# A change to a kernel

A Trainium2 kernel in Tile. Each change is traced through the code before it is run; then its result is given, and at the end why.

## The inputs

From the reference program:

~~~python
D_MODEL = 2048
BATCH = 1
SEQ = 256
DEPTH = 2
N_EVEN = (DEPTH + 1) // 2
N_ODD = DEPTH // 2
A_HEAD_DIM = 64
A_HEADS = D_MODEL // 128
A_KV_HEADS = A_HEADS // 8
A_WIDTH = A_HEADS * A_HEAD_DIM
A_KV_WIDTH = A_KV_HEADS * A_HEAD_DIM
WINDOW = 128
A_BLOCK = 128
ROPE_THETA = 10000.0
B_HEAD_DIM = 128
B_HEADS = (D_MODEL // 2) // B_HEAD_DIM
B_WIDTH = B_HEADS * B_HEAD_DIM
B_CHUNK = 16
LB_FLOOR = 1e-30
C_HEAD_DIM = 128
C_HEADS = D_MODEL // C_HEAD_DIM
C_WIDTH = C_HEADS * C_HEAD_DIM
C_BLOCK = 128
EVEN_SPLITS = [A_WIDTH, A_KV_WIDTH, A_KV_WIDTH, A_WIDTH, B_WIDTH, B_WIDTH, B_WIDTH, B_WIDTH]
EVEN_IN = sum(EVEN_SPLITS)
EVEN_MIX = A_WIDTH + B_WIDTH
ODD_IN = 4 * C_WIDTH
EPS = 1e-6
HEAD_DIM = 128
N_HEADS = D_MODEL // HEAD_DIM
BRANCH_WIDTH = N_HEADS * HEAD_DIM
DSWA_PATTERNS = ((128, 1), (512, 4), (2048, 16))
N_GROUPS = 3
DSWA_QBLOCK = 128
MOBA_BLOCK = 256
MOBA_TOPK = 3
MOBA_QCHUNK = 16
N_MIXERS = 2
N_A = (DEPTH + 1) // 2
N_B = DEPTH // 2
NEG = -1e30
def setup_inputs(seed=0):
    out = dict(first_inputs(seed))
    for name, value in second_inputs(seed + 1).items():
        if name != "x":
            out[name + "_2"] = value
    return out
def setup_inputs(seed=0):
    import zlib
    import numpy as np
    out = dict(_drawn_inputs(seed))
    spreads = {}
    factors = {'ln_even': 4.323,
     'q_norm_a': 8.0,
     'k_norm_a': 8.0,
     'sinks_a': 8.0,
     'g_norm_b': 6.285,
     'ln_odd': 5.235,
     'norm_w_2': 8.0,
     'mod_b_2': 5.685,
     'final_norm_w_2': 2.843}
    for name, (base, spread) in spreads.items():
        noise = np.random.default_rng([zlib.crc32(name.encode()), seed]).standard_normal(out[name].shape)
        drawn = base * np.exp(spread * noise) if base else spread * noise
        out[name] = __import__('jax').numpy.asarray(drawn.astype(out[name].dtype))
    for name, factor in factors.items():
        out[name] = (out[name] * factor).astype(out[name].dtype)
    return out
~~~

## The kernel

This version passes the check below. Parts that the changes do not touch are left out, as marked.

~~~python
from collections import deque
from contextlib import ExitStack
import numpy as np
import concourse.bass as bass
import concourse.tile as tile
from concourse import mybir
from concourse._compat import with_exitstack
F32 = mybir.dt.float32
F32R = mybir.dt.float32r
I32 = mybir.dt.int32
AF = mybir.ActivationFunctionType
ALU = mybir.AluOpType
AX = mybir.AxisListType
D = 2048
NT = 256
NKC = 16
EPS = 1e-6
NEG = -1e30
RAW_B, HI_B, LO_B = 4, 5, 4
PAGE_B, T2_B = 9, 10
C_ID, C_ONE, C_NONE, C_NU, C_LT, C_LE, C_LET, C_GTT, C_COS, C_SIN = (
    0, 128, 256, 384, 512, 640, 768, 896, 1024, 1088)
C_W = 1152
L_W = 1536
def _consts():
    i = np.arange(128)
    cp = np.zeros((128, C_W), np.float32)
    cp[:, C_ID:C_ID + 128] = np.eye(128)
    cp[:, C_ONE:C_ONE + 128] = 1.0
    cp[:, C_NONE:C_NONE + 128] = -1.0
    cp[:, C_NU:C_NU + 128] = -(i[:, None] > i[None, :]).astype(np.float32)
    cp[:, C_LT:C_LT + 128] = i[:, None] < i[None, :]
    cp[:, C_LE:C_LE + 128] = i[None, :] <= i[:, None]
    cp[:, C_LET:C_LET + 128] = i[:, None] <= i[None, :]
    cp[:, C_GTT:C_GTT + 128] = i[:, None] > i[None, :]
    half = 32
    inv = (1.0 / (np.float32(10000.0) ** (np.arange(half, dtype=np.float32) / np.float32(half))))
    ang = np.arange(NT, dtype=np.float32)[:, None] * inv.astype(np.float32)[None, :]
    cos = np.cos(ang).astype(np.float32).reshape(2, 128, half).transpose(1, 0, 2)
    sin = np.sin(ang).astype(np.float32).reshape(2, 128, half).transpose(1, 0, 2)
    cp[:, C_COS:C_COS + 64] = cos.reshape(128, 64)
    cp[:, C_SIN:C_SIN + 64] = sin.reshape(128, 64)
    ce = np.zeros((128, L_W), np.float32)
    for l in range(7):
        m = 1 << l
        same = (i[:, None] // (2 * m)) == (i[None, :] // (2 * m))
# ... lines 47 to 50 left out
    dist = t[:, None] - t[None, :]
    for g, ok in enumerate([(dist >= 0) & (dist <= 128), (dist >= 0) & (dist % 4 == 0),
                            (dist >= 0) & (dist % 16 == 0), dist >= 0]):
        dm = np.where(ok, dist, 1e33).astype(np.float32)
        cd[:, g * 384:g * 384 + 128] = dm[:128, :128]
        cd[:, g * 384 + 128:g * 384 + 384] = dm[128:, :]
    return cp, ce, cd
class Act:
    def __init__(self):
        self.hi = [None] * 4
        self.lo = [None] * 4
class Chunk:
    def __init__(self, w, c0, n, mode="x", bm=False, done=None, done_b=None, kind="in"):
        self.w, self.c0, self.n, self.mode, self.bm = w, c0, n, mode, bm
        self.done, self.done_b, self.kind = done, done_b, kind
        self.ps = None
        self.pieces = []
        self.started = set()
class Raw:
    def __init__(self, kind, src, k, n):
        self.kind, self.src, self.k, self.n = kind, src, k, n
        self.t = None
        self.left = 0
class Piece:
    def __init__(self, raw, k0, nk, n, kc0):
        self.raw, self.k0, self.nk, self.n, self.kc0 = raw, k0, nk, n, kc0
        self.hi = self.lo = None
class ModUnit:
    def __init__(self, raw, part, col, kg, j):
        self.raw, self.part, self.col, self.kg, self.j = raw, part, col, kg, j
@with_exitstack
def two_stacks_kernel(ctx: ExitStack, tc: tile.TileContext, A, out, layers="EODM"):
    nc = tc.nc
    V, S, G, PE = nc.vector, nc.scalar, nc.gpsimd, nc.tensor
    P = lambda **k: ctx.enter_context(tc.tile_pool(**k))
    p_c = P(name="c", bufs=1)
    p_act = P(name="act", bufs=12)
    p_raw = P(name="raw", bufs=RAW_B)
    p_hi = P(name="whi", bufs=HI_B)
    p_lo = P(name="wlo", bufs=LO_B)
    p_pg = P(name="pg", bufs=PAGE_B)
    p_t2 = P(name="t2", bufs=T2_B)
    p_sm = P(name="sm", bufs=40)
    p_ps = P(name="ps", bufs=2, space=bass.MemoryType.PSUM)
    p_pb = P(name="pb", bufs=4, space=bass.MemoryType.PSUM)
    p_dr = P(name="dr", bufs=1, space=bass.MemoryType.DRAM)
    def page(n="pg"):
        return p_pg.tile([128, 1024], F32, tag="pg", name=n)
    def t2(n="t2"):
        return p_t2.tile([128, 512], F32, tag="t2", name=n)
    def sm(n="sm"):
        return p_sm.tile([128, 16], F32, tag="sm", name=n)
    def bank(n="bk"):
        return p_pb.tile([128, 512], F32, tag="b", name=n)
    def act32r(n):
        return p_act.tile([128, 4, 256], F32R, tag="a", name=n)
    def mm(o, l, r, start=True, stop=True, **k):
        PE.matmul(o, l, r, start=start, stop=stop, skip_group_check=True, **k)
    def tr(o, i):
        PE.transpose(o, i, ident)
    def act(o, i, f, **k):
        S.activation(o, i, f, **k)
    def tt(o, a, b, op):
        V.tensor_tensor(o, a, b, op=op)
    def ts(o, a, s1, s2, op0, op1=None):
        if op1 is None:
            V.tensor_scalar(o, a, s1, None, op0=op0)
        else:
            V.tensor_scalar(o, a, s1, s2, op0=op0, op1=op1)
    def stt(o, a, s, b, op0, op1):
        V.scalar_tensor_tensor(o, a, s, b, op0=op0, op1=op1)
    MUL, ADD, SUB, MAX, MIN = ALU.mult, ALU.add, ALU.subtract, ALU.max, ALU.min
    x = p_c.tile([128, 2, D], F32, name="x")
    cp = p_c.tile([128, C_W], F32, name="cp")
    mh = p_c.tile([128, 16], F32, name="mh")
    cs = p_c.tile([128, 16], F32, name="cs")
    x1 = p_c.tile([1, 128], F32, name="x1")
    ident = cp[:, C_ID:C_ID + 128]
    ones = cp[:, C_ONE:C_ONE + 128]
    pri, bg = deque(), deque()
    width = [2]
    def adv(g):
        try:
            next(g)
            return True
        except StopIteration:
            return False
    def pump(npri=1):
        for _ in range(npri):
            if pri and not adv(pri[0]):
                pri.popleft()
        for g in list(bg)[:width[0]]:
            if not adv(g):
                bg.remove(g)
    def flush_pri():
        while pri:
            if not adv(pri[0]):
                pri.popleft()
    def flush_until(cond, what):
        n = 0
        while not cond():
            pump()
            n += 1
            assert n < 4000, what
# ... lines 155 to 159 left out
    def dma_ahead(most=RAW_B):
        while raws and live_raw[0] < most:
            r = raws.popleft()
            r.t = p_raw.tile([128, 2048], F32, tag="r", name="raw")
            nc.sync.dma_start(r.t.rearrange("p (k n) -> p k n", n=r.n), r.src)
            live_raw[0] += 1
    def raw_done(r):
        r.left -= 1
        if r.left == 0:
            live_raw[0] -= 1
    def split_hi():
        while hi_ptr and n_hi[0] < HI_B and hi_ptr[0].raw.t is not None:
            p = hi_ptr.popleft()
            p.hi = p_hi.tile([128, 1024], F32R, tag="h", name="whi")
            act(p.hi, p.raw.t[:, p.k0 * p.n:(p.k0 + p.nk) * p.n], AF.Copy)
            n_hi[0] += 1
    def split_lo(maxmod=2):
        nm = 0
        while units:
            u = units[0]
            if u.raw.t is None:
                return
            if isinstance(u, ModUnit):
                if nm >= maxmod:
                    return
                nm += 1
                mod_unit(u)
            else:
                if n_lo[0] >= LO_B or u.hi is None:
                    return
                u.lo = p_lo.tile([128, 1024], F32R, tag="l", name="wlo")
                V.tensor_sub(u.lo, u.raw.t[:, u.k0 * u.n:(u.k0 + u.nk) * u.n], u.hi.bitcast(F32))
                n_lo[0] += 1
            units.popleft()
            raw_done(u.raw)
            dma_ahead()
    def ahead():
        split_hi()
        split_lo()
        dma_ahead()
        split_hi()
    def release(p):
        p.hi = p.lo = None
        n_hi[0] -= 1
        n_lo[0] -= 1
# ... lines 205 to 207 left out
    def mod_unit(u):
        key = (u.part, u.col)
        src = u.raw.t[:, u.j * 512:(u.j + 1) * 512]
        kc = u.kg * 4 + u.j
        if kc == 0:
            mod_acc[key] = t2("macc")
            ts(mod_acc[key], src, cs[:, 0:1], None, MUL)
        else:
            stt(mod_acc[key], src, cs[:, kc:kc + 1], mod_acc[key], MUL, ADD)
        if kc == NKC - 1:
            bg.appendleft(mod_fin(key))
    def mod_fin(key):
# ... lines 220 to 226 left out
        bk = bank("mb")
# ... lines 228 to 231 left out
        if col == 3:
# ... lines 233 to 243 left out
            dr = p_dr.tile([D], F32, name=f"mod{i}{p}")
            G.dma_start(dr.rearrange("(a b) -> a b", b=128), r[0:16, 0:128])
            mod_row[part] = dr
    def mod_units(parts):
# ... lines 248 to 258 left out
        return us
    def silu_gen(ps, dst, after=None):
        a = dst
        act(a, ps, AF.Abs)
        yield
        act(a, a, AF.Exp, scale=-1.0)
        yield
        act(a, a, AF.Ln, bias=1.0)
        yield
        stt(a, ps, 0.0, a, MIN, SUB)
        yield
        act(a, a, AF.Exp)
        yield
        tt(a, a, ps, MUL)
        if after is not None:
            after()
    def silu2_gen(ps, dst):
        act(dst, ps, AF.Tanh, scale=0.5)
        yield
        stt(dst, dst, 1.0, ps, ADD, MUL)
    class Norm:
        def __init__(self, s_src, sh_src=None):
            self.s_src, self.sh_src = s_src, sh_src
            self.ss = None
            self.xs = [None] * 4
            self.sb = {}
            self.idx = [0, 0]
            self.h = {}
            self.r = {}
            self.sh = None
            self.ht = Act()
        def prefetch(self, c0, n):
            t = t2("sb")
            G.dma_start(t[:, 0:n], self.s_src()[c0:c0 + n].partition_broadcast(128))
            self.sb[c0] = t
        def load_shift(self):
            if self.sh_src is not None:
                self.sh = [page("sh"), page("sh")]
                for k in range(2):
                    G.dma_start(self.sh[k], self.sh_src()[k * 1024:(k + 1) * 1024].partition_broadcast(128))
        def chunk(self, c0, n, bs, last=True):
# ... lines 300 to 303 left out
            if self.xs[q] is None:
                self.xs[q] = p_act.tile([128, 2, 512], F32, tag="a", name="xs")
# ... lines 306 to 312 left out
            if len(bs) == 2:
                tt(self.xs[q][:, :, o:o + n], x[:, :, c0:c0 + n],
                   sb[:, None, 0:n].to_broadcast([128, 2, n]), MUL)
            else:
                b = bs[0]
                tt(self.xs[q][:, b, o:o + n], x[:, b, c0:c0 + n], sb[:, 0:n], MUL)
        def rstd(self, b):
            r = sm("rstd")
            V.tensor_reduce(r[:, 0:1], self.ss[:, b * 8:b * 8 + 8], axis=AX.X, op=ADD)
            ts(r[:, 0:1], r[:, 0:1], 1.0 / D, EPS, MUL, ADD)
            G.tensor_tensor(r[:, 1:2], r[:, 0:1], mh[:, 0:1], op=ALU.pow)
            self.r[b] = r[:, 1:2]
        def hq(self, b):
            self.h[b] = [page("h"), page("h")]
            for q in range(4):
                o = self.h[b][q // 2][:, (q % 2) * 512:(q % 2) * 512 + 512]
                if self.sh is not None:
                    stt(o, self.xs[q][:, b, :], self.r[b],
                        self.sh[q // 2][:, (q % 2) * 512:(q % 2) * 512 + 512], MUL, ADD)
                else:
                    ts(o, self.xs[q][:, b, :], self.r[b], None, MUL)
        def T(self, b, q, ht):
            if ht.hi[q] is None:
                ht.hi[q] = act32r("hhi")
                ht.lo[q] = act32r("hlo")
            src = self.h[b][q // 2]
            bk = bank("hT")
            for j in range(4):
                c = (q % 2) * 512 + j * 128
                tr(bk[:, j * 128:(j + 1) * 128], src[:, c:c + 128])
            bv = bk.rearrange("p (k t) -> p k t", k=4)
            hi = ht.hi[q][:, :, b * 128:(b + 1) * 128]
            act(hi, bv, AF.Copy)
            V.tensor_sub(ht.lo[q][:, :, b * 128:(b + 1) * 128], bv, hi.bitcast(F32))
    yt = [Act()]
    def yT_gen(pg, q, gate=None):
        Y = yt[0]
# ... lines 350 to 352 left out
        yield
        yv = pg.rearrange("p (b f) -> p b f", b=2)
        Y.hi[q] = hi = act32r("yhi")
        lo = act32r("ylo")
        for k2 in range(2):
            bk = bank("yT")
            for k in range(2):
                for b in range(2):
                    kc = k2 * 2 + k
                    tr(bk[:, (k * 2 + b) * 128:(k * 2 + b + 1) * 128], yv[:, b, kc * 128:(kc + 1) * 128])
            bv = bk.rearrange("p (k t) -> p k t", k=2)
            act(hi[:, k2 * 2:k2 * 2 + 2, :], bv, AF.Copy)
            V.tensor_sub(lo[:, k2 * 2:k2 * 2 + 2, :], bv, hi[:, k2 * 2:k2 * 2 + 2, :].bitcast(F32))
            yield
        Y.lo[q] = lo
    def v3(ps):
        return ps.rearrange("p (b f) -> p b f", b=2)
    def ev_T(ps, scale, dst):
        t = page("qk")
        act(t, ps, AF.Copy, scale=scale)
        tv = t.rearrange("p (b f) -> p b f", b=2)
        yield
        o = page("qkT")
        for k2 in range(2):
            bk = bank("qkT")
            for k in range(2):
                for b in range(2):
                    hh = k2 * 2 + k
                    tr(bk[:, (k * 2 + b) * 128:(k * 2 + b + 1) * 128], tv[:, b, hh * 128:(hh + 1) * 128])
            if k2 == 0:
                act(o[:, 0:512], bk, AF.Copy)
            else:
                V.tensor_copy(o[:, 512:1024], bk)
            yield
        dst.append(o.rearrange("p (h t) -> p h t", h=4))
    def ev_copy(ps, dst):
        t = page("v")
        act(t, ps, AF.Copy)
        dst.append(t.rearrange("p (b f) -> p b f", b=2))
        yield
    def ev_silu(ps, dst):
        t = page("sg")
        yield from silu_gen(ps, t)
        dst.append(t.rearrange("p (b f) -> p b f", b=2))
    def ev_silu2(ps, dst):
        t = page("sg")
        yield from silu2_gen(ps, t)
        dst.append(t.rearrange("p (b f) -> p b f", b=2))
    def layer_E():
        cl = p_c.tile([128, L_W], F32, tag="cl", name="cl")
        nc.sync.dma_start(cl, A["const_e"])
        W = A["w_in_even"][0]
        tb = p_pg.tile([128, 1024], F32, tag="pg", name="ropetab")
        ms = p_t2.tile([128, 512], F32, tag="t2", name="emisc")
        gn = ms[:, 0:128]
        qw, kw = ms[:, 128:192], ms[:, 192:256]
# ... lines 409 to 420 left out
        G.dma_start(lbt, A["lower_bounds"][0].rearrange("(h p) -> p h", p=128))
        cos = cp[:, C_COS:C_COS + 64].rearrange("p (b f) -> p b f", b=2)
        sin = cp[:, C_SIN:C_SIN + 64].rearrange("p (b f) -> p b f", b=2)
        tabs = []
        def prepare():
            for k, (w, sc) in enumerate([(qw, 0.125), (kw, 1.0)]):
                Ct = tb[:, k * 256:k * 256 + 128].rearrange("p (b f) -> p b f", b=2)
                St = tb[:, k * 256 + 128:k * 256 + 256].rearrange("p (b f) -> p b f", b=2)
                w1 = w[:, None, 0:32].to_broadcast([128, 2, 32])
                w2 = w[:, None, 32:64].to_broadcast([128, 2, 32])
                stt(Ct[:, :, 0:32], cos, sc, w1, MUL, MUL)
                stt(Ct[:, :, 32:64], cos, sc, w2, MUL, MUL)
                stt(St[:, :, 0:32], sin, -sc, w2, MUL, MUL)
                stt(St[:, :, 32:64], sin, sc, w1, MUL, MUL)
                tabs.append((Ct, St))
            tt(lb, lbt, lbt, SUB)
# ... lines 437 to 439 left out
            tt(lb, lb, lb, SUB)
            ts(col1, lb, -1.0, 1.0, MUL, ADD)
            ts(colA, lb, 1e-30, None, MAX)
            tt(colk, lb, colA, SUB)
            act(colC, col1, AF.Ln)
            act(colA, colA, AF.Ln, scale=float(2.0 ** 60))
            ts(colA, colA, float(60 * np.log(2.0)), None, SUB)
            tt(colCA, colC, colA, SUB)
        st = {}
        def rope(src, H, tab, outp):
            Ct, St = tab
            n = H * 64
            s4 = src.rearrange("p b (h d) -> p b h d", d=64)
            sq = page("sq")
            sv = sq[:, 0:2 * n].rearrange("p (b n) -> p b n", b=2)
            act(sv, src, AF.Square)
            yield
            r = sm("rq")
# ... lines 458 to 516 left out
        def ev_g(ps, c):
            t = page("ag")
            yield from silu_gen(ps, t)
            while st["ny", c] < 4:
                yield
            y = st.pop(("y", c)).rearrange("p b f -> p (b f)")
            tt(y, y, t, MUL)
            bg.appendleft(yT_gen(y, c, gate=late))
# ... lines 525 to 607 left out
        def ev_bq(ps, hf):
            t = page("bq")
            yield from silu_gen(ps, t)
            st["bq", hf] = t
            bg.append(levels(hf))
        def ev_bi(ps, hf):
            t = page("bi")
            act(t, ps, AF.Copy)
            st["bi", hf] = t.rearrange("p (b f) -> p b f", b=2)
            yield
        def ev_bg(ps, hf):
            t = page("bg")
            yield from silu_gen(ps, t)
            t4 = t.rearrange("p (g d) -> p g d", d=128)
            tt(t4, t4, gn[:, None, :].to_broadcast([128, 8, 128]), MUL)
            st["bg", hf] = t.rearrange("p (b f) -> p b f", b=2)
        def levels(hf):
# ... lines 625 to 639 left out
            def expo(l):
                m = 1 << l
                E = page("E")
                act(vw(E, m)[:, :, 1, :], vw(Pp, m)[:, :, 1, :], AF.Exp)
                act(vw(E, m)[:, :, 0, :], vw(Sp, m)[:, :, 0, :], AF.Exp)
                return E
            def factors(l, E):
                m = 1 << l
                vE, vP, vS = vw(E, m), vw(Pp, m), vw(Sp, m)
                if l < 7:
                    nb = 512 // m
                    tt(vS[:, :, 0, :], vS[:, :, 0, :], vP[:, :, 1, m - 1:m].to_broadcast([128, nb, m]), ADD)
                    tt(vP[:, :, 1, :], vP[:, :, 1, :], vP[:, :, 0, m - 1:m].to_broadcast([128, nb, m]), ADD)
                tt(vE[:, :, 1, :], vE[:, :, 1, :], vw(q, m)[:, :, 1, :], MUL)
                tt(vE[:, :, 0, :], vE[:, :, 0, :], vw(k, m)[:, :, 0, :], MUL)
# ... lines 655 to 670 left out
            E = expo(0)
# ... lines 672 to 674 left out
            for l in range(1, 8):
# ... lines 676 to 679 left out
                E = En
                yield
            del En
            yield
            products(7, E)
            del E, Sp, Pp, q, k
            while ("bi", hf) not in st:
                yield
# ... lines 688 to 690 left out
            for b in range(2):
                bk = bank("oB")
                for h in range(4):
                    w = slice(h * 128, (h + 1) * 128)
                    mm(bk[:, w], Ad[b][:, w], v[:, b, w], stop=(b == 0))
                    if b == 1:
                        mm(bk[:, w], Ax[:, w], v[:, 0, w], start=False)
                o = t2("oB")
                act(o, bk, AF.Copy)
                os_.append(o)
            yield
            r = sm("rB")
            for b in range(2):
                sq = t2("sqB")
                act(sq, os_[b], AF.Square)
                V.tensor_reduce(r[:, b * 4:b * 4 + 4], h4(sq), axis=AX.X, op=ADD)
            ts(r[:, 0:8], r[:, 0:8], 1.0 / 128, EPS, MUL, ADD)
            r2 = sm("rB2")
            G.tensor_tensor(r2[:, 0:8], r[:, 0:8], mh[:, 0:8], op=ALU.pow)
            while ("bg", hf) not in st:
                yield
            yield
            sg = st.pop(("bg", hf))
            y = page("yb")
            yv = y.rearrange("p (b f) -> p b f", b=2)
            for b in range(2):
                tt(h4(os_[b]), h4(os_[b]), r2[:, b * 4:b * 4 + 4, None].to_broadcast([128, 4, 128]), MUL)
                tt(yv[:, b, :], os_[b], sg[:, b, :], MUL)
            bg.appendleft(yT_gen(y, 2 + hf, gate=None))
            yield
        ch = []
        c = lambda c0, n, f, mode="x", bm=False: ch.append(Chunk(W, c0, n, mode, bm, done=f))
        c(1024, 256, lambda ps: pri.append(ev_kv(ps)), bm=True)
        for k in range(2):
            c(3328 + 512 * k, 512, lambda ps, k=k: pri.append(ev_f(ps, k)), "w")
            c(2304 + 512 * k, 512, lambda ps, k=k: pri.append(ev_bq(ps, k)), "w")
            c(4352 + 512 * k, 512, lambda ps, k=k: pri.append(ev_bi(ps, k)))
            c(5376 + 512 * k, 512, lambda ps, k=k: pri.append(ev_bg(ps, k)))
        for k in range(2):
            c(512 * k, 512, lambda ps, k=k: pri.append(ev_q(ps, k)))
        for k in range(2):
            c(1280 + 512 * k, 512, lambda ps, k=k: pri.append(ev_g(ps, k)))
        return ch, None
    def layer_O():
        W = A["w_in_odd"][0]
        def head(st, h):
            qT, kT, v, sg, y = st["q"][0], st["k"][0], st["v"][0], st["g"], st["y"]
            z = bank("z")
            mm(z[:, 0:256], kT[:, h, 0:128], qT[:, h, :])
            mm(z[:, 256:384], kT[:, h, 128:256], qT[:, h, 128:256])
            a = t2("oa")[:, 0:384]
            z = z[:, 0:384]
            act(a, z, AF.Abs)
            act(a, a, AF.Exp, scale=-1.0)
            act(a, a, AF.Ln, bias=1.0)
            yield
            nl = t2("onl")[:, 0:384]
            ls = t2("ols")[:, 0:384]
            stt(nl, z, 0.0, a, MAX, ADD)
            stt(ls, z, 0.0, a, MIN, SUB)
            dg = lambda t: t.rearrange("p (a b) -> p a b", b=128)[:, 0:3:2, :]
            lt = cp[:, None, C_LT:C_LT + 128].to_broadcast([128, 2, 128])
            tt(dg(nl), dg(nl), lt, MUL)
            yield
            yield
            rc = bank("rc")
            nu, no = cp[:, C_NU:C_NU + 128], cp[:, C_NONE:C_NONE + 128]
            mm(rc[:, 0:256], nu, nl[:, 0:256], stop=False)
            mm(rc[:, 128:256], no, nl[:, 256:384], start=False)
            mm(rc[:, 256:384], nu, nl[:, 256:384], start=False)
            tt(ls, ls, rc[:, 0:384], ADD)
            act(ls, ls, AF.Exp)
            yield
            tt(dg(ls), dg(ls), lt, MUL)
            yield
            yield
            while not st["g"]:
                yield
            o = bank("oO")
            vh = lambda b: v[:, b, h * 128:(h + 1) * 128]
            mm(o[:, 0:128], ls[:, 0:128], vh(0))
            mm(o[:, 128:256], ls[:, 128:256], vh(0), stop=False)
            mm(o[:, 128:256], ls[:, 256:384], vh(1), start=False)
            tt(y[:, :, h * 128:(h + 1) * 128], o[:, 0:256].rearrange("p (b f) -> p b f", b=2),
               st["g"][0][:, :, h * 128:(h + 1) * 128], MUL)
            st["n"] += 1
            if st["n"] == 4:
                bg.appendleft(yT_gen(st["yp"], st["i"], gate=late if st["i"] >= 2 else None))
                st.clear()
            yield
        def start(st):
            st["yp"] = page("yO")
            st["y"] = st["yp"].rearrange("p (b f) -> p b f", b=2)
            for h in range(4):
                bg.append(head(st, h))
        def then(gen, f):
            yield from gen
            f()
        ch = []
        for g in range(4):
            st = {"q": [], "k": [], "v": [], "g": [], "n": 0, "i": g}
            add512(ch, W, g * 512, g == 0,
                   lambda ps, st=st: pri.append(ev_T(ps, 128.0 ** -0.5, st["q"])))
            add512(ch, W, 2048 + g * 512, False, lambda ps, st=st: pri.append(ev_T(ps, 1.0, st["k"])))
            add512(ch, W, 4096 + g * 512, False,
                   lambda ps, st=st: pri.append(then(ev_copy(ps, st["v"]), lambda: start(st))))
            add512(ch, W, 6144 + g * 512, False, lambda ps, st=st: pri.append(ev_silu(ps, st["g"])))
        return ch, None
    def add512(ch, W, c0, first, f):
        if not first:
            ch.append(Chunk(W, c0, 512, "x", False, done=f))
            return
        ch.append(Chunk(W, c0, 256, "x", True, done=lambda ps: None))
        a = ch[-1]
        ch.append(Chunk(W, c0 + 256, 256, "x", False, done=f))
        ch[-1].join = a
    def layer_DM(which):
        W = A["a_w_in_2"][0] if which == "D" else A["b_w_in_2"][0]
        NG = 3 if which == "D" else 1
        cl_h = []
        def setup():
            if which == "D" or "D" not in layers:
                t = p_c.tile([128, L_W], F32, tag="cl", name="cld")
                nc.sync.dma_start(t, A["const_d"])
                cl_h.append(t)
                dm_const[:] = [t]
            else:
                cl_h.append(dm_const[0])
        def head(st, tri, g, h):
            hg = st["i"] * 4 + h
            slope = float(2.0 ** (-8.0 * (hg + 1) / 16))
            qT, kT, v = tri["q"][0], tri["k"][0], tri["v"][0]
            dm = cl_h[0][:, (g if which == "D" else 3) * 384:(g if which == "D" else 3) * 384 + 384]
            sp = bank("s")
            mm(sp[:, 0:128], qT[:, h, 0:128], kT[:, h, 0:128])
            mm(sp[:, 128:384], qT[:, h, 128:256], kT[:, h, :])
            s = t2("sD")
            stt(s[:, 0:384], dm, -slope, sp[:, 0:384], MUL, ADD)
            yield
            m = sm("mD")
            V.tensor_reduce(m[:, 0:1], s[:, 0:128], axis=AX.X, op=MAX, negate=True)
            V.tensor_reduce(m[:, 1:2], s[:, 128:384], axis=AX.X, op=MAX, negate=True)
            if g > 0:
                mo = st["m", h]
                tt(m[:, 0:2], m[:, 0:2], mo[:, 0:2], MIN)
                tt(m[:, 4:6], m[:, 0:2], mo[:, 0:2], SUB)
                act(m[:, 4:6], m[:, 4:6], AF.Exp)
            act(s[:, 0:128], s[:, 0:128], AF.Exp, bias=m[:, 0:1], accum_out=m[:, 2:3])
            act(s[:, 128:384], s[:, 128:384], AF.Exp, bias=m[:, 1:2], accum_out=m[:, 3:4])
            yield
            yield
            if g > 0:
                tt(mo[:, 2:4], mo[:, 2:4], m[:, 4:6], MUL)
                tt(m[:, 2:4], m[:, 2:4], mo[:, 2:4], ADD)
            pb = bank("pT")
            for k in range(3):
                tr(pb[:, k * 128:(k + 1) * 128], s[:, k * 128:(k + 1) * 128])
            pT = t2("pTD")
            act(pT[:, 0:384], pb[:, 0:384], AF.Copy)
            yield
            yield
            last = g == NG - 1
            if last:
                while not st["z"]:
                    yield
            o = bank("oD")
            vh = lambda b: v[:, b, h * 128:(h + 1) * 128]
            mm(o[:, 0:128], pT[:, 0:128], vh(0))
            mm(o[:, 128:256], pT[:, 128:256], vh(0), stop=False)
            mm(o[:, 128:256], pT[:, 256:384], vh(1), start=False)
            orun = st["o"][:, :, h * 128:(h + 1) * 128]
            ov = o[:, 0:256].rearrange("p (b f) -> p b f", b=2)
            if last:
                ts(m[:, 6:8], m[:, 2:4], 2.0, None, MUL)
                V.reciprocal(m[:, 8:10], m[:, 6:8])
            if g == 0 and not last:
                act(orun, ov, AF.Copy)
            elif g > 0:
                for b in range(2):
                    stt(orun[:, b, :], orun[:, b, :], m[:, 4 + b:5 + b], ov[:, b, :], MUL, ADD)
            if last:
                src = ov if NG == 1 else orun
                for b in range(2):
                    stt(orun[:, b, :], src[:, b, :], m[:, 8 + b:9 + b],
                        st["z"][0][:, b, h * 128:(h + 1) * 128], MUL, MUL)
                st["n"] += 1
                if st["n"] == 4:
                    bg.appendleft(yT_gen(st["yp"], st["i"], gate=late if st["i"] >= 2 else None))
                    st.clear()
            else:
                st["m", h] = m
            tri["n"] += 1
            if tri["n"] == 4:
                tri.clear()
            yield
        def start(st, tri, g):
            if g == 0:
                st["yp"] = page("yD")
                st["o"] = st["yp"].rearrange("p (b f) -> p b f", b=2)
            for h in range(4):
                bg.append(head(st, tri, g, h))
        def then(gen, f):
            yield from gen
            f()
        ch = []
        for i in range(4):
            st = {"z": [], "n": 0, "i": i}
            for g in range(NG):
                tri = {"q": [], "k": [], "v": [], "n": 0}
                b0 = g * 3 * D + i * 512
                add512(ch, W, b0, i == 0 and g == 0,
                       lambda ps, tri=tri: pri.append(ev_T(ps, 128.0 ** -0.5, tri["q"])))
                add512(ch, W, b0 + D, False, lambda ps, tri=tri: pri.append(ev_T(ps, 1.0, tri["k"])))
                add512(ch, W, b0 + 2 * D, False,
                       lambda ps, tri=tri, st=st, g=g: pri.append(
                           then(ev_copy(ps, tri["v"]), lambda: start(st, tri, g))))
            add512(ch, W, 3 * NG * D + i * 512, False, lambda ps, st=st: pri.append(ev_silu2(ps, st["z"])))
        return ch, setup
    dm_const = []
    late_flag = [False]
    def late():
        return late_flag[0]
    def out_chunks(w, gate, nxt):
        ch = []
        for c0, n in ((0, 512), (512, 512), (1024, 512), (1536, 256), (1792, 256)):
            bm = c0 == 1792
            def evac(ps, bs, c0=c0, n=n, bm=bm):
                pv = v3(ps)[:, :, 0:n]
                gb = gates.pop(c0) if gate is not None and bs[-1] == 1 else gates.get(c0)
                if gate is not None:
                    if len(bs) == 2:
                        tmp = page("gx").rearrange("p (b f) -> p b f", b=2)[:, :, 0:n]
                        tt(tmp, pv, gb[:, None, 0:n].to_broadcast([128, 2, n]), MUL)
                        yield
                        tt(x[:, :, c0:c0 + n], x[:, :, c0:c0 + n], tmp, ADD)
                    else:
                        b = bs[0]
                        tmp = t2("gx")[:, 0:n]
                        tt(tmp, pv[:, b, :], gb[:, 0:n], MUL)
                        tt(x[:, b, c0:c0 + n], x[:, b, c0:c0 + n], tmp, ADD)
                else:
                    if len(bs) == 2:
                        tt(x[:, :, c0:c0 + n], x[:, :, c0:c0 + n], pv, ADD)
                    else:
                        b = bs[0]
                        tt(x[:, b, c0:c0 + n], x[:, b, c0:c0 + n], pv[:, b, :], ADD)
                if not bm:
                    yield
                nxt.chunk(c0, n, bs)
                if bm:
                    nxt.rstd(bs[0])
                    if final[0]:
                        store(nxt, bs[0])
                    else:
                        nxt.hq(bs[0])
            k = Chunk(w, c0, n, "x", bm, kind="out")
            k.evac = evac
            if bm:
                def done_b(ps, b, evac=evac):
                    flush_pri()
                    for _ in evac(ps, [b]):
                        pass
                k.done_b = done_b
                k.done = lambda ps: None
            else:
                k.done = lambda ps, evac=evac: pri.append(evac(ps, [0, 1]))
            ch.append(k)
# ... lines 958 to 960 left out
    def store(nn, b):
        ov = out[0].rearrange("(b p) f -> p b f", p=128)
        for q in range(4):
            o = t2("fo")
            ts(o, nn.xs[q][:, b, :], nn.r[b], None, MUL)
            nc.sync.dma_start(ov[:, b, q * 512:(q + 1) * 512], o)
    korder = {"E": (2, 3, 0, 1), "O": (0, 1, 2, 3), "D": (0, 1, 2, 3), "M": (0, 1, 2, 3)}
    def make_pieces(c, order=(0, 1, 2, 3)):
        wv = c.w.rearrange("(k p) n -> p k n", p=128)
        rk = 4 if c.n == 512 else 8
        starts = [q * 4 for q in order] if rk == 4 else [order[0] // 2 * 8, order[2] // 2 * 8]
        for r0 in starts:
            r = Raw("w", wv[:, r0:r0 + rk, c.c0:c.c0 + c.n], rk, c.n)
            r.left = 2
            for j in range(2):
                c.pieces.append(Piece(r, j * rk // 2, rk // 2, c.n, r0 + j * rk // 2))
        c.k_first, c.k_last = c.pieces[0].kc0, c.pieces[-1].kc0 + c.pieces[-1].nk - 1
        return c.pieces
# ... lines 979 to 990 left out
    with tc.manual_schedule():
# ... lines 992 to 994 left out
        def load_x(b):
            for k in range(2):
                nc.sync.dma_start(x[:, b, k * 1024:(k + 1) * 1024], xv[:, b, k * 1024:(k + 1) * 1024])
        plans = []
        norms = [norm_of[l]() for l in layers] + [norm_of["F"]()]
        for li, l in enumerate(layers):
            ch, setup = lay[l]()
            oc = out_chunks(w_out[l], gate_of[l], norms[li + 1])
            ws = []
            for c in ch:
                ws += make_pieces(c)
            mu = mod_units(mods[l]) if set(layers) & set("DM") else []
            seq, k = [], 0
            span = max(1, len(ws) - 16)
            for j, p in enumerate(ws):
                seq.append(p)
                while k < len(mu) and 16 + k * (span - 16) / len(mu) <= j:
# ... lines 1012 to 1026 left out
        def silu_c():
            G.dma_start(cs, A["c_2"][0].rearrange("(p k) -> p k", k=16))
            yield
            e1, e2 = sm("c1"), sm("c2")
            act(e1, cs, AF.Abs)
            act(e1, e1, AF.Exp, scale=-1.0)
            act(e1, e1, AF.Ln, bias=1.0)
            yield
            stt(e2, cs, 0.0, e1, MIN, SUB)
            act(e2, e2, AF.Exp)
            yield
            tt(cs, cs, e2, MUL)
        norm = norms[0]
        lnr = [page("lnr"), page("lnr")]
        for k in range(2):
            S.dma_start(lnr[k][0:1, :], norm.s_src()[k * 1024:(k + 1) * 1024].unsqueeze(0))
        load_x(0)
        nc.sync.dma_start(cp, A["const_p"])
        dma_ahead(1)
        load_x(1)
        dma_ahead()
        V.memset(x1, 1.0)
        for q in range(4):
            norm.sb[q * 512] = bk = bank("lnb")
            mm(bk, x1, lnr[q // 2][0:1, (q % 2) * 512:(q % 2) * 512 + 512])
        for b in range(2):
            for c0 in range(0, D, 512):
                norm.chunk(c0, 512, [b])
            norm.rstd(b)
            norm.hq(b)
            if b == 0:
                split_hi()
                split_lo()
        norm.sb.clear()
        del lnr
        def mm_step(c, p, bs, act_, kcs=None):
            flush_until(lambda: (split_hi(), split_lo(), dma_ahead(), p.lo is not None)[-1], "split")
            if c.ps is None:
                while len(pri) > 1 and getattr(c, "join", None) is None:
                    pump()
                c.ps = c.join.ps if getattr(c, "join", None) is not None else \
                    p_ps.tile([128, 1024], F32, tag="m", name="ps")
                c.off = 256 if getattr(c, "join", None) is not None else 0
            hi = p.hi.rearrange("p (k n) -> p k n", n=p.n)
            lo = p.lo.rearrange("p (k n) -> p k n", n=p.n)
            for k in range(p.nk):
                kc = p.kc0 + k
                ah, al = act_.hi[kc // 4][:, kc % 4, :], act_.lo[kc // 4][:, kc % 4, :]
                if c.mode == "x":
                    pv = c.ps.rearrange("p (b f) -> p b f", b=2)
                    for b in bs:
                        o = pv[:, b, c.off:c.off + c.n]
                        w = slice(b * 128, (b + 1) * 128)
                        st_ = kc == c.k_first
                        mm(o, ah[:, w], hi[:, k, :], start=st_, stop=False)
                        mm(o, ah[:, w], lo[:, k, :], start=False, stop=False)
                        mm(o, al[:, w], hi[:, k, :], start=False, stop=kc == c.k_last)
                else:
                    pv = c.ps.rearrange("p (f t) -> p f t", f=4)
                    for f in range(4):
                        w = slice(f * 128, (f + 1) * 128)
                        st_ = kc == c.k_first and f % 2 == 0
                        mm(pv[:, f, :], hi[:, k, w], ah, start=st_, stop=False)
                        mm(pv[:, f, :], hi[:, k, w], al, start=False, stop=False)
                        mm(pv[:, f, :], lo[:, k, w], ah, start=False, stop=kc == c.k_last)
        for li, (l, ch, setup, oc, po) in enumerate(plans):
            norm, nxt = norms[li], norms[li + 1]
            width[0] = 3 if l == "E" else 2
            yt[0] = Act()
            late_flag[0] = False
            if setup is not None:
                setup()
            for ci, c in enumerate(ch):
                if c.bm:
                    ht = norm.ht
# ... lines 1102 to 1105 left out
                    for b in range(2):
                        for j, p in enumerate(c.pieces):
                            for tb_, tq in hooks.get((b, j), []):
                                norm.T(tb_, tq, ht)
# ... lines 1110 to 1138 left out
            def prefetch(c):
                if gate_of[l] is not None:
                    t = t2("gate")
                    G.dma_start(t[:, 0:c.n], mod_row[gate_of[l]][c.c0:c.c0 + c.n].partition_broadcast(128))
                    gates[c.c0] = t
                nxt.prefetch(c.c0, c.n)
            def need(q):
                flush_until(lambda: yt[0].lo[q] is not None, f"y{q}")
            def run(c, ps_, bs=(0, 1), rel=True):
                for p in ps_:
                    need(p.kc0 // 4)
                    mm_step(c, p, bs, yt[0])
                    if rel:
                        release(p)
                    ahead()
                    pump()
# ... lines 1155 to 1187 left out
_INS = ['x', 'ln_even', 'w_in_even', 'q_norm_a', 'k_norm_a', 'sinks_a', 'lower_bounds', 'g_norm_b', 'w_out_even',
        'ln_odd', 'w_in_odd', 'w_out_odd', 'c_2', 'norm_w_2', 'mod_w_2', 'mod_b_2', 'a_w_in_2', 'a_w_out_2',
        'b_w_in_2', 'b_w_out_2', 'final_norm_w_2']
def kernel(**inputs):
# ... lines 1192 to 1197 left out
    src = {n: np.ascontiguousarray(inputs[n]) for n in _INS}
    src["const_p"], src["const_e"], src["const_d"] = _consts()
    for name, a in src.items():
        arrays[f"in_{name}_dram"] = a
        aps[name] = nc.dram_tensor(f"in_{name}_dram", a.shape, _mybir.dt.from_np(a.dtype), kind="ExternalInput").ap()
    o = nc.dram_tensor("out_0_dram", (1, NT, D), F32, kind="ExternalOutput").ap()
# ... lines 1204 to 1208 left out
~~~

## The check

Each version is built for the chip and then run in the instruction-level simulator with its race detector on. The run must end, and the outputs must be finite and agree with the reference within bounds. A version can fail by a data race, a semaphore race, a deadlock, NaN or inf, wrong values, a read of memory that it has not written, or a refusal by the build. The simulator fills memory that was never written with NaN and refuses most reads of bytes that still belong to an earlier tile. Tile gives a tile its slot at its first write; tiles of one tag take their slots in the order in which the code first writes them, while other ready work may be reordered; a deadlock over slots is found when the kernel is built.

## Change 1, to the kernel above

~~~diff
--- before.py
+++ after.py
@@ -94,10 +94,10 @@
     p_ps = P(name="ps", bufs=2, space=bass.MemoryType.PSUM)
     p_pb = P(name="pb", bufs=4, space=bass.MemoryType.PSUM)
     p_dr = P(name="dr", bufs=1, space=bass.MemoryType.DRAM)
-    def page(n="pg"):
-        return p_pg.tile([128, 1024], F32, tag="pg", name=n)
-    def t2(n="t2"):
-        return p_t2.tile([128, 512], F32, tag="t2", name=n)
+    def page(n="pg", dt=F32):
+        return p_pg.tile([128, 1024], dt, tag="pg", name=n)
+    def t2(n="t2", dt=F32):
+        return p_t2.tile([128, 512], dt, tag="t2", name=n)
     def sm(n="sm"):
         return p_sm.tile([128, 16], F32, tag="sm", name=n)
     def bank(n="bk"):
@@ -106,6 +106,13 @@
         return p_act.tile([128, 4, 256], F32R, tag="a", name=n)
     def mm(o, l, r, start=True, stop=True, **k):
         PE.matmul(o, l, r, start=start, stop=stop, skip_group_check=True, **k)
+    def mm3(o, l, r, start=True, stop=True):
+        mm(o, l[0], r[0], start=start, stop=False)
+        mm(o, l[0], r[1], start=False, stop=False)
+        mm(o, l[1], r[0], start=False, stop=stop)
+    def split(hi, lo, src):
+        act(hi, src, AF.Copy)
+        V.tensor_sub(lo, src, hi.bitcast(F32))
     def tr(o, i):
         PE.transpose(o, i, ident)
     def act(o, i, f, **k):
@@ -125,6 +132,8 @@
     mh = p_c.tile([128, 16], F32, name="mh")
     cs = p_c.tile([128, 16], F32, name="cs")
     x1 = p_c.tile([1, 128], F32, name="x1")
+    cr = p_c.tile([128, 256], F32R, name="cr")
+    no, nu = cr[:, 0:128], cr[:, 128:256]
     ident = cp[:, C_ID:C_ID + 128]
     ones = cp[:, C_ONE:C_ONE + 128]
     pri, bg = deque(), deque()
@@ -372,24 +381,26 @@
         act(t, ps, AF.Copy, scale=scale)
         tv = t.rearrange("p (b f) -> p b f", b=2)
         yield
-        o = page("qkT")
+        hi, lo = page("qkThi", F32R), page("qkTlo", F32R)
         for k2 in range(2):
             bk = bank("qkT")
             for k in range(2):
                 for b in range(2):
                     hh = k2 * 2 + k
                     tr(bk[:, (k * 2 + b) * 128:(k * 2 + b + 1) * 128], tv[:, b, hh * 128:(hh + 1) * 128])
-            if k2 == 0:
-                act(o[:, 0:512], bk, AF.Copy)
-            else:
-                V.tensor_copy(o[:, 512:1024], bk)
-            yield
-        dst.append(o.rearrange("p (h t) -> p h t", h=4))
+            split(hi[:, k2 * 512:k2 * 512 + 512], lo[:, k2 * 512:k2 * 512 + 512], bk)
+            yield
+        dst.extend(t.rearrange("p (h t) -> p h t", h=4) for t in (hi, lo))
     def ev_copy(ps, dst):
-        t = page("v")
-        act(t, ps, AF.Copy)
-        dst.append(t.rearrange("p (b f) -> p b f", b=2))
-        yield
+        hi, lo = page("vhi", F32R), page("vlo", F32R)
+        act(hi, ps, AF.Copy)
+        yield
+        V.tensor_sub(lo, ps, hi.bitcast(F32))
+        dst.extend(t.rearrange("p (b f) -> p b f", b=2) for t in (hi, lo))
+        yield
+    def then(gen, f):
+        yield from gen
+        yield from f()
     def ev_silu(ps, dst):
         t = page("sg")
         yield from silu_gen(ps, t)
@@ -734,43 +745,49 @@
     def layer_O():
         W = A["w_in_odd"][0]
         def head(st, h):
-            qT, kT, v, sg, y = st["q"][0], st["k"][0], st["v"][0], st["g"], st["y"]
-            z = bank("z")
-            mm(z[:, 0:256], kT[:, h, 0:128], qT[:, h, :])
-            mm(z[:, 256:384], kT[:, h, 128:256], qT[:, h, 128:256])
+            y, v = st["y"], st["v"]
+            z = st["z", h]
             a = t2("oa")[:, 0:384]
-            z = z[:, 0:384]
             act(a, z, AF.Abs)
             act(a, a, AF.Exp, scale=-1.0)
             act(a, a, AF.Ln, bias=1.0)
             yield
             nl = t2("onl")[:, 0:384]
-            ls = t2("ols")[:, 0:384]
             stt(nl, z, 0.0, a, MAX, ADD)
+            ls = a
             stt(ls, z, 0.0, a, MIN, SUB)
+            del st["z", h], z
             dg = lambda t: t.rearrange("p (a b) -> p a b", b=128)[:, 0:3:2, :]
             lt = cp[:, None, C_LT:C_LT + 128].to_broadcast([128, 2, 128])
             tt(dg(nl), dg(nl), lt, MUL)
             yield
+            nh, nlo = t2("onh", F32R)[:, 0:384], t2("onlo", F32R)[:, 0:384]
+            split(nh, nlo, nl)
+            yield
             yield
             rc = bank("rc")
-            nu, no = cp[:, C_NU:C_NU + 128], cp[:, C_NONE:C_NONE + 128]
-            mm(rc[:, 0:256], nu, nl[:, 0:256], stop=False)
-            mm(rc[:, 128:256], no, nl[:, 256:384], start=False)
-            mm(rc[:, 256:384], nu, nl[:, 256:384], start=False)
+            for k, t in enumerate((nh, nlo)):
+                mm(rc[:, 0:256], nu, t[:, 0:256], start=k == 0, stop=False)
+                mm(rc[:, 128:256], no, t[:, 256:384], start=False, stop=False)
+                mm(rc[:, 256:384], nu, t[:, 256:384], start=False, stop=k == 1)
             tt(ls, ls, rc[:, 0:384], ADD)
+            yield
             act(ls, ls, AF.Exp)
             yield
             tt(dg(ls), dg(ls), lt, MUL)
             yield
+            wh, wl = nh, nlo
+            split(wh, wl, ls)
             yield
             while not st["g"]:
                 yield
+            yield
             o = bank("oO")
-            vh = lambda b: v[:, b, h * 128:(h + 1) * 128]
-            mm(o[:, 0:128], ls[:, 0:128], vh(0))
-            mm(o[:, 128:256], ls[:, 128:256], vh(0), stop=False)
-            mm(o[:, 128:256], ls[:, 256:384], vh(1), start=False)
+            vh = lambda b: [t[:, b, h * 128:(h + 1) * 128] for t in v]
+            w = lambda k: [t[:, k * 128:(k + 1) * 128] for t in (wh, wl)]
+            mm3(o[:, 0:128], w(0), vh(0))
+            mm3(o[:, 128:256], w(1), vh(0), stop=False)
+            mm3(o[:, 128:256], w(2), vh(1), start=False)
             tt(y[:, :, h * 128:(h + 1) * 128], o[:, 0:256].rearrange("p (b f) -> p b f", b=2),
                st["g"][0][:, :, h * 128:(h + 1) * 128], MUL)
             st["n"] += 1
@@ -782,10 +799,17 @@
             st["yp"] = page("yO")
             st["y"] = st["yp"].rearrange("p (b f) -> p b f", b=2)
             for h in range(4):
+                z = bank("z")
+                q = lambda w: [t[:, h, w] for t in st["q"]]
+                k = lambda w: [t[:, h, w] for t in st["k"]]
+                mm3(z[:, 0:256], k(slice(0, 128)), q(slice(0, 256)))
+                mm3(z[:, 256:384], k(slice(128, 256)), q(slice(128, 256)))
+                zs = t2("oz")[:, 0:384]
+                act(zs, z[:, 0:384], AF.Copy)
+                st["z", h] = zs
                 bg.append(head(st, h))
-        def then(gen, f):
-            yield from gen
-            f()
+                yield
+            del st["q"], st["k"]
         ch = []
         for g in range(4):
             st = {"q": [], "k": [], "v": [], "g": [], "n": 0, "i": g}
@@ -817,16 +841,7 @@
             else:
                 cl_h.append(dm_const[0])
         def head(st, tri, g, h):
-            hg = st["i"] * 4 + h
-            slope = float(2.0 ** (-8.0 * (hg + 1) / 16))
-            qT, kT, v = tri["q"][0], tri["k"][0], tri["v"][0]
-            dm = cl_h[0][:, (g if which == "D" else 3) * 384:(g if which == "D" else 3) * 384 + 384]
-            sp = bank("s")
-            mm(sp[:, 0:128], qT[:, h, 0:128], kT[:, h, 0:128])
-            mm(sp[:, 128:384], qT[:, h, 128:256], kT[:, h, :])
-            s = t2("sD")
-            stt(s[:, 0:384], dm, -slope, sp[:, 0:384], MUL, ADD)
-            yield
+            s, v = tri["s", h], tri["v"]
             m = sm("mD")
             V.tensor_reduce(m[:, 0:1], s[:, 0:128], axis=AX.X, op=MAX, negate=True)
             V.tensor_reduce(m[:, 1:2], s[:, 128:384], axis=AX.X, op=MAX, negate=True)
@@ -845,8 +860,9 @@
             pb = bank("pT")
             for k in range(3):
                 tr(pb[:, k * 128:(k + 1) * 128], s[:, k * 128:(k + 1) * 128])
-            pT = t2("pTD")
-            act(pT[:, 0:384], pb[:, 0:384], AF.Copy)
+            del tri["s", h], s
+            pT = [t2("pTh", F32R)[:, 0:384], t2("pTl", F32R)[:, 0:384]]
+            split(pT[0], pT[1], pb[:, 0:384])
             yield
             yield
             last = g == NG - 1
@@ -854,10 +870,11 @@
                 while not st["z"]:
                     yield
             o = bank("oD")
-            vh = lambda b: v[:, b, h * 128:(h + 1) * 128]
-            mm(o[:, 0:128], pT[:, 0:128], vh(0))
-            mm(o[:, 128:256], pT[:, 128:256], vh(0), stop=False)
-            mm(o[:, 128:256], pT[:, 256:384], vh(1), start=False)
+            vh = lambda b: [t[:, b, h * 128:(h + 1) * 128] for t in v]
+            p = lambda k: [t[:, k * 128:(k + 1) * 128] for t in pT]
+            mm3(o[:, 0:128], p(0), vh(0))
+            mm3(o[:, 128:256], p(1), vh(0), stop=False)
+            mm3(o[:, 128:256], p(2), vh(1), start=False)
             orun = st["o"][:, :, h * 128:(h + 1) * 128]
             ov = o[:, 0:256].rearrange("p (b f) -> p b f", b=2)
             if last:
@@ -887,11 +904,21 @@
             if g == 0:
                 st["yp"] = page("yD")
                 st["o"] = st["yp"].rearrange("p (b f) -> p b f", b=2)
+            gi = g if which == "D" else 3
+            dm = cl_h[0][:, gi * 384:gi * 384 + 384]
             for h in range(4):
+                slope = float(2.0 ** (-8.0 * (st["i"] * 4 + h + 1) / 16))
+                q = lambda w: [t[:, h, w] for t in tri["q"]]
+                k = lambda w: [t[:, h, w] for t in tri["k"]]
+                sp = bank("s")
+                mm3(sp[:, 0:128], q(slice(0, 128)), k(slice(0, 128)))
+                mm3(sp[:, 128:384], q(slice(128, 256)), k(slice(0, 256)))
+                s = t2("sD")
+                stt(s[:, 0:384], dm, -slope, sp[:, 0:384], MUL, ADD)
+                tri["s", h] = s
                 bg.append(head(st, tri, g, h))
-        def then(gen, f):
-            yield from gen
-            f()
+                yield
+            del tri["q"], tri["k"]
         ch = []
         for i in range(4):
             st = {"z": [], "n": 0, "i": i}
@@ -1046,6 +1073,7 @@
         load_x(1)
         dma_ahead()
         V.memset(x1, 1.0)
+        act(cr, cp[:, C_NONE:C_NONE + 256], AF.Copy)
         for q in range(4):
             norm.sb[q * 512] = bk = bank("lnb")
             mm(bk, x1, lnr[q // 2][0:1, (q % 2) * 512:(q % 2) * 512 + 512])
~~~

### Trace

1. The diff, hunk by hunk.
- `page` and `t2` take a dtype; tags and counts stay "pg" 9 and "t2" 10.
- `mm3` and `split` are added: three float32r products, and a hi/lo pair.
- `cr` is [128,256] F32R in pool "c"; `no`, `nu` are its halves.
- `ev_T` yields two "pg" tiles instead of one; `ev_copy` likewise. `then` now runs `yield from f()`.
- Layer O: the scores move into `start`, go to a new "t2" tile `oz`, and `head` takes `onh` and `onlo` but drops `ols`.
- Layer D/M: the scores move into `start`, `sD` is stored in `tri["s", h]`, and `pT` becomes a pair.
- `act(cr, cp[:, C_NONE:C_NONE + 256], AF.Copy)` fills `cr`.

2. Is `cr` laid out as named? C_NONE = 256 and C_NU = 384, so columns 0:128 hold -1 and 128:256 hold the strict mask. That matches `no, nu`. The `cp` DMA stands above the `act`, and layer O reads `cr` much later. Closed by the added line.

3. Space. Pool "c": 16384 + 4608 + 64 + 64 + 512 + 6144 + 1024 = 28800 B. The others: act 49152, raw 32768, whi 20480, wlo 16384, pg 36864, t2 20480, sm 2560. The sum is 207488 B against about 208 KiB, so it fits.

4. Operand types. In `mm3` and in the `rc` matmuls every l and r is F32R on both sides: q/k/v pairs, `nh`/`nlo` with `nu`/`no`, `wh`/`wl` with v, and `pT` with v. Each hi is written by ACT with an F32R output, each lo by `tensor_sub` with one PSUM or SBUF source plus the bitcast hi. VectorE takes at most one PSUM input; in `V.tensor_sub(lo, ps, hi.bitcast(F32))` only `ps` is PSUM. Legal.

5. Are the PSUM bits kept in `rc`? The first matmul on [0:256] has start and clears the bank's bits. [128:256] then adds onto its columns. [256:384] finds clear bits and overwrites. The trip k=1 adds everywhere. The PSUM page of the Trainium skill states that a start clears bits over the whole bank, not data. In `o`, [0:128] is complete before the start on [128:256], and the w(2) group has `start=False`. In `z` and `sp` the first group is also finished before the second start. Sound.

6. Orientation. O: z[key, query] with k stationary, as before. D: q stationary, k moving, as before. `wh, wl = nh, nlo` are overwritten after the `rc` matmuls have read them; Tile tracks that WAR. The values should hold.

7. Lifetimes in `start`. `del st["q"], st["k"]` runs one priority advance after head 3 is appended, while head 3 needs ten advances before `st.clear()`. No KeyError follows. In D, `tri.clear()` comes after `del tri["q"]` likewise.

8. "pg" slots in O, nine in all. Let pump 0 be the end of a v chunk, with about 8 pieces per chunk (the loop over pieces is partly left out). `ev_copy` takes pumps 1 and 2; `start` runs on 3, 4, 5, 6 and ends at 7. At most q2 + k2 + v2 + y = 7 there, and 8 with the held y of the preceding gated group. After 7, v2 + y + sg = 4. The next q gives 6 after its temporary leaves. The next k at pump 26 gives 6 + 1 + 2 = 9. Heads 2 and 3 finish near 26, freeing v before the next v chunk near 33. It is tight, but it fits.

9. "pg" slots in D: y + v2 + q2 + t + k2 = 8, or 9 with a gated y. Each head has six advances, so v leaves before k arrives unless heads run singly. It fits.

10. "t2" slots in O, ten in all. `start` creates z0..z3 on pumps 3..6, and `bg` has `width[0]` = 2.
- Pump 3: z0, a0.
- Pump 4: z1; head 0 takes nl0 and drops z0 (`del st["z", h], z`); head 1 takes a1.
- Pump 5: z2; head 0 takes nh0, nlo0; head 1 takes nl1 and drops z1. Held: a0, nl0, nh0, nlo0, a1, nl1, z2 = 7.
- Pump 6: z3; head 1 takes nh1, nlo1. Held: four for head 0, four for head 1, z2, z3 = 10.

11. Is `nl` given back after `split(nh, nlo, nl)`? No `del nl` follows, and the generator frame keeps the name until it ends. The code's style (`del lnr`, `del En`, `p.hi = p.lo = None` beside `n_hi[0] -= 1`) might suggest, though no page says so, that dropping the last reference is what frees a tile. Under that reading nl0 and nl1 stay live. `ls = a` keeps `a` live as well. Heads 0 and 1 then stop at `while not st["g"]`. The g chunk ends near pump 8 and `silu_gen` needs six advances, so the 10 are held from about pump 6 to pump 15, in each ungated group.

12. Who else holds a "t2" slot in that span? `mod_unit` does `mod_acc[key] = t2("macc")` at kc 0 and keeps it through kc 15, that is over four raw tiles, then `mod_fin` reads it. The units are interleaved among the pieces from piece 16 on (`while k < len(mu) and 16 + k * (span - 16) / len(mu) <= j`). With layers "EODM" the condition `set(layers) & set("DM")` is true for every layer's plan. Which parts `mods["O"]` lists is left out. The modulation of D must be ready for the norm after O, so units in O are likely but not shown.

13. With one accumulator live, the demand is 11 against `T2_B` = 10. If `macc` is older, the `V.tensor_sub` that first writes nlo1 waits for a slot. The accumulator's release needs later `stt` instructions on the same in-order VectorE queue; the heads' release also needs the final `tt` behind it. If `macc` is the newer one, its `ts` on VectorE waits for a head whose remaining VectorE work stands behind it. Either way the wait closes on itself under manual schedule.

14. Did the old code have this margin? Its heads held a, nl, ls: 2 × 3 = 6, with z in PSUM, leaving four slots. The change adds one per active head and two waiting `oz`, using all four.

15. "t2" in D: on pump 6, s2, s3 and two pairs make 6, plus an accumulator 7. That closes. `bank` use: `start` releases each z after its copy, so four "b" banks suffice. `ps` is held one pump longer and leaves on pump 2, before the next `p_ps` need near pump 8.

16. Weighing. Arithmetic, bits, operand types, space and pages hold up. The one place that does not is the "t2" pool in layer O: ten slots filled by two heads and two waiting scores, beside the modulation accumulator. It rests on reference-based release and on units being present in O, which the left-out lines would settle. The forecast is a slot deadlock found at build; should those two assumptions fail, the version would pass.

Verdict before the run: it deadlocks (chance of passing: 36 in 100).

### Result

The version deadlocked.

~~~text
DeadlockException: Deadlock detected!
Tile vlo_15859 (needed by I-15884, InstTensorTensor from kernel.py::398) is waiting for a slot of tag 'pg' of pool 'pg' (bufs=9); all of that tag's slots are held by qkThi_15502, qkThi_15692, qkTlo_15503, qkTlo_15693, vhi_15267, vhi_15858, vlo_15268, yD_13242, yD_15306.
Tile raw_15935 (needed by I-15936, InstDMACopy from kernel.py::173) is waiting for a slot of tag 'r' of pool 'raw' (bufs=4); all of that tag's slots are held by raw_15789, raw_15835, raw_15838, raw_15882.
If the tiles on a line above must be live at the same time, raise bufs= for their tag or give some of them another tag.
  line 1232, in kernel: with _tile.TileContext(nc) as tc:
~~~

## Trying a fix

The "pg" line counts nine holders: two q/k pairs (4), the preceding `vhi_15267`, `vlo_15268`, the new `vhi_15858`, and two `yD`; `vlo_15859` is tenth. The raw line is likely downstream. `yD_13242` must belong to `i` = 2, gated by `late`; `yD_15306` to `i` = 3. The gated `yT_gen`, put first by `appendleft`, occupies one of the two `width` places, so heads run singly: four times six advances against 24 pieces per q/k/v triple. With `start` beginning at pump 3, any likely `mod_fin` delay leaves old v unread when `ev_copy` writes the next pair. The paired v in `ev_copy` and pairs in `ev_T` removed the slack. A repair can finish old heads earlier; SBUF leaves about 5,300 B, so one 4096 B page is possible too, but restoring the second head place treats the cause.

~~~diff
--- before.py
+++ after.py
@@ -905,4 +905,5 @@
                 st["yp"] = page("yD")
                 st["o"] = st["yp"].rearrange("p (b f) -> p b f", b=2)
+            width[0] = 3 if st["i"] == 3 and g < NG - 1 else 2
             gi = g if which == "D" else 3
             dm = cl_h[0][:, gi * 384:gi * 384 + 384]
~~~

For `i` = 3, groups 0 and 1, two heads advance beside the gated generator. Their last v reads come near pump 14, ahead of the next v near 25, leaving y2 + q2 + k2 + v2 = 8 pages. Two heads need about six "t2" slots plus accumulators, as in earlier groups. The last group returns to width 2, so its tail keeps its old pressure. Left-out width changes or a hidden deadlock in M or the output phase remain risks. Chance of passing: 70 in 100.

The patched version passed the check.

The run confirms that a second head in groups 0 and 1 of `i` = 3 cures the fault with `PAGE_B` at 9 (it was not run on a chip). The change is kept whole and no order is added; the margin still rests on pacing. "`yD_13242` must belong to `i` = 2" and the place in `bg` that the gated generator holds lean on left-out lines of `yT_gen`, though the passing run fits both; the share of `mod_fin` stays unproven. After `i` = 3, O and M have no further v chunk.

## Why change 1 failed

A pool slot returns only once its tile's last readers can run. An output page waiting for `late` therefore costs twice: it holds its own slot, and its generator takes a place in `bg`, which keeps the old v pair live longer. Before the change q, k and v took one page each: even with old q, k and v still held, the new three and two y made 8 of 9.

On a chip. The build stops while the instructions are being ordered, so no program exists and nothing reaches a chip.

The trace in hindsight. The outcome was right by a wrong cause: steps 10 to 14 and 16 blame "t2" in layer O, but the message names "pg" with `yD` tiles. Step 9 decided it, and its "It fits" is false: the count stops at the k pair and leaves out the next v pair. Its own exception, "unless heads run singly", was the case to follow up. With the old v pair still live, two y, two v pairs, q and k make 2 + 4 + 2 + 2 = 10.

The deadlock that step 13 forecasts does not occur: the patched version leaves layer O and `T2_B` = 10 untouched, and builds. Step 16's claims that pages hold up and that "The one place that does not is the "t2" pool" are false for the failing version.

To carry over. When a change makes more tiles of one tag live at once, as a split into hi/lo pairs does, without raising `bufs`, count the live tiles of that tag at each point where a further one is first written, with every earlier tile whose last use may still be ahead, such as the previous group's pair or a held output page. Do not assume that earlier consumers have finished: count how many of them can advance while a gated generator holds a place in their queue.
